# A change to a kernel

A Trainium2 kernel in Tile. Each change is traced through the code before it is run; then its result is given, and at the end why.

## The inputs

From the reference program:

~~~python
D_MODEL = 1024
BATCH = 1
SEQ = 256
DEPTH = 2
DEC_BATCH = 1
DEC_SEQ = 512
PAST_LEN = 128
HEAD_DIM = 64
BLOCK = 128
A_GROUPS = 8
A_WIDTH = A_GROUPS * HEAD_DIM
B_HEADS = 8
B_KV = 2
WINDOW = 128
C_HEADS = 8
C_KV = 2
ROPE_THETA = 10000.0
GRID_W = 64
N_BUCKETS = 32
MAX_DIST = 128
D_FF = 2816
CONV_W = 3
EPS = 1e-6
N_BRANCH = 3
BR_WIDTH = 512
A_IN = 2 * A_WIDTH
B_IN = (B_HEADS + 2 * B_KV) * HEAD_DIM
C_IN = (C_HEADS + 2 * C_KV) * HEAD_DIM
IN_WIDTH = A_IN + B_IN + C_IN
kernel_name = 'hybrid_gated_parallel_encoder'
f32 = jnp.float32
_drawn_inputs = setup_inputs
def setup_inputs(seed: int = 0) -> dict:
    key = jax.random.key(seed)
    ks = jax.random.split(key, 24)
    def nrm(k, shape, scale):
        return jax.random.normal(k, shape, f32) * scale
    L, D = DEPTH, D_MODEL
    return {
        'x_prompt': nrm(ks[0], (BATCH, SEQ, D), 1.0),
        'x_sample': nrm(ks[1], (DEC_BATCH, DEC_SEQ, D), 1.0),
        'rel_bias': nrm(ks[2], (N_BUCKETS, B_HEADS), 0.5),
        'norm1_g': 1.0 + nrm(ks[3], (L, D), 0.1),
        'w_in': nrm(ks[4], (L, D, IN_WIDTH), D ** -0.5),
        'ln_v_g': 1.0 + nrm(ks[5], (L, A_WIDTH), 0.1),
        'ln_v_b': nrm(ks[6], (L, A_WIDTH), 0.05),
        'w_spatial': nrm(ks[7], (L, A_GROUPS, BLOCK, BLOCK), BLOCK ** -0.5),
        'b_spatial': 1.0 + nrm(ks[8], (L, A_GROUPS, BLOCK), 0.1),
        'sink': nrm(ks[9], (L, B_HEADS), 0.5),
        'q_norm_g': 1.0 + nrm(ks[10], (L, HEAD_DIM), 0.1),
        'k_norm_g': 1.0 + nrm(ks[11], (L, HEAD_DIM), 0.1),
        'w_gate': nrm(ks[12], (L, D, N_BRANCH * D), D ** -0.5),
        'b_gate': nrm(ks[13], (L, N_BRANCH * D), 0.05),
        'w_branch': nrm(ks[14], (L, N_BRANCH, BR_WIDTH, D), BR_WIDTH ** -0.5),
        'w_out': nrm(ks[15], (L, D, D), D ** -0.5),
        'norm2_g': 1.0 + nrm(ks[16], (L, D), 0.1),
        'w_up': nrm(ks[17], (L, D, 2 * D_FF), D ** -0.5),
        'conv_w': nrm(ks[18], (L, CONV_W, 2 * D_FF), CONV_W ** -0.5),
        'conv_b': nrm(ks[19], (L, 2 * D_FF), 0.05),
        'w_down': nrm(ks[20], (L, D_FF, D), D_FF ** -0.5),
        'final_g': 1.0 + nrm(ks[21], (D,), 0.1),
    }
def setup_inputs(seed=0):
    import zlib
    import numpy as np
    out = dict(_drawn_inputs(seed))
    spreads = {}
    factors = {'sink': 8.0, 'q_norm_g': 6.487, 'k_norm_g': 6.817, 'b_gate': 4.066}
    for name, (base, spread) in spreads.items():
        noise = np.random.default_rng([zlib.crc32(name.encode()), seed]).standard_normal(out[name].shape)
        drawn = base * np.exp(spread * noise) if base else spread * noise
        out[name] = __import__('jax').numpy.asarray(drawn.astype(out[name].dtype))
    for name, factor in factors.items():
        out[name] = (out[name] * factor).astype(out[name].dtype)
    return out
~~~

## The kernel

This version passes the check below. Parts that the changes do not touch are left out, as marked.

~~~python
import math
from contextlib import ExitStack, contextmanager
import numpy as np
import concourse.bass as bass
import concourse.tile as tile
from concourse import mybir
from concourse._compat import with_exitstack
F32 = mybir.dt.float32
F32R = mybir.dt.float32r
AF = mybir.ActivationFunctionType
ALU = mybir.AluOpType
AX = mybir.AxisListType
PSUM = bass.MemoryType.PSUM
DRAM = bass.MemoryType.DRAM
P = 128
D = 1024
KD = D // P
S0, S1 = 512, 256
T = S0 + S1
NT = T // P
DEPTH = 2
HD = 64
WINDOW = 128
N_BUCKETS = 32
MAX_DIST = 128
GRID_W = 64
D_FF = 2816
NJ = D_FF // P
FFC = [(0, 6), (6, 6), (12, 5), (17, 5)]
HT = T // 2
HW = T + 3
EPS = 1e-6
BIG = 1e30
SEQS = ((0, 4), (4, 2))
VN1, VN2, VBG, VCW, VCB, VBS, VSK, VFG = 0, 8, 16, 40, 172, 216, 224, 232
NV = 240
def plan():
    r = []
    for l in range(DEPTH):
# ... lines 40 to 43 left out
        r += [("in", l, 1024 + 128 * m) for m in range(4)]
        def gb(n):
            o = []
            for mp in range(4):
                o += [("gate", l, n, 2 * mp), ("gate", l, n, 2 * mp + 1), ("br", l, n, mp)]
            return o
        r += gb(0)
        for c in (1792 + 512, 1792, 1792 + 256):
            r += [("in2", l, c, s) for s in (0, 1)]
        r += gb(1) + gb(2)
        r += [("out", l, m) for m in range(KD)]
        for s in ffn_steps(l):
            if s[0] == "pc":
                r.append(("pc", l, s[1], s[2]))
            elif s[0] in ("dp", "dd"):
                r.append(("down", l, s[1], s[2]))
    return r
def ffn_steps(l):
    r = []
    for c, (j0, nj) in enumerate(FFC):
        for g in range(j0, j0 + nj):
            mid = g > j0
            r.append(("pc", g, "P1"))
            r += [("pc", g - 1, "P4")] * mid
            r.append(("pc", g, "P2"))
            r += [("pc", g - 1, "P3")] * mid
            r += [("pc", g, q) for q in ("P6", "P5", "P7")]
        cuts = (0, HT, T)
        if l == DEPTH - 1 and c == len(FFC) - 1:
            cuts = (0, S0)
        r.append(("dp", c, 0, cuts))
        r += [("pc", j0 + nj - 1, q) for q in ("P4", "P3")]
        r += [("dp", c, m, cuts) for m in (1, 2)]
        r += [("df", c, m, cuts) for m in range(3)]
        r += [("dd", c, m, cuts) for m in range(3, KD)]
        if l == DEPTH - 1 and c == len(FFC) - 1:
            r += [("dd", c, m, (S0, T)) for m in range(KD)]
    return r
def chunk_len(e):
    return FFC[e[2]][1] * P if e[0] == "down" else 1024
def loads():
    r = []
    for j, e in enumerate(plan()):
        if e[0] != "pc":
            r.append(("plain", j, e))
        elif e[3] == "P1":
            r += [("y", j, e), ("x", j, e)]
    return r
@with_exitstack
def encoder_kernel(ctx, tc, x_d, w_d, vec_d, ln_d, rope_d, gqk_d, oneh_d, relb_d, mask_d, id_d, y_d):
    nc = tc.nc
    PE, ACT, DVE, POOL = nc.tensor, nc.scalar, nc.vector, nc.gpsimd
    const = ctx.enter_context(tc.tile_pool(name="const", bufs=1))
    up = ctx.enter_context(tc.tile_pool(name="units", bufs=23))
    pp = ctx.enter_context(tc.tile_pool(name="pages", bufs=7))
    wraw = ctx.enter_context(tc.tile_pool(name="wraw", bufs=2))
    whl = ctx.enter_context(tc.tile_pool(name="whl", bufs=3))
    sm = ctx.enter_context(tc.tile_pool(name="small", bufs=6))
    psd = ctx.enter_context(tc.tile_pool(name="psd", bufs=1, space=PSUM))
    dram = ctx.enter_context(tc.tile_pool(name="dram", bufs=1, space=DRAM))
    cnt = [0]
    def nm(s):
        cnt[0] += 1
        return f"{s}{cnt[0]}"
    def unit(dt=F32R):
        return up.tile([P, 2, T], dt, tag="u", name=nm("u"))
    def page(w=T, dt=F32):
        return pp.tile([P, w], dt, tag="pg", name=nm("pg"))
    ph = {}
    @contextmanager
    def phase(name):
        ffn = name == "ffn"
        with ExitStack() as es:
            ph["sb"] = es.enter_context(tc.tile_pool(name=nm(name), bufs=1, reuse_waits="tile"))
            ph["ps"] = es.enter_context(tc.tile_pool(name=nm("ps" + name), bufs=1, space=PSUM, reuse_waits="tile"))
            ph["ns"], ph["nd"] = (2, 3) if ffn else (4, 2)
            yield
            turn["d"] = 0
    def side(w=T):
        return ph["sb"].tile([P, w], F32, tag="sd", name=nm("sd"), bufs=3)
    turn = {"d": 0}
    def dps(i=None):
        i = turn["d"] if i is None else i
        turn["d"] = (i + 1) % ph["nd"]
        return (ph["ps"] if i == 2 else psd).tile([P, 2, 512], F32, tag=f"d{i}", name=nm("d"))
    def sps():
        return ph["ps"].tile([P, 512], F32, tag="s", name=nm("s"), bufs=ph["ns"])
    def small(w):
        return sm.tile([P, w], F32, tag=f"sm{w}", name=nm("sm"))
    def h2(ap):
        return ap.rearrange("p (h n) -> p h n", h=2)
    def fl(ap):
        return ap.bitcast(F32)
    ident = const.tile([P, P], F32, name="ident")
    identr = const.tile([P, P], F32R, name="identr")
    ones = const.tile([P, P], F32, name="ones")
    neghalf = const.tile([P, 24], F32, name="neghalf")
    zero = const.tile([P, 1], F32, name="zero")
    PL = plan()
    class Stream:
        def __init__(self):
            self.raw = {}
            self.hl = {}
            self.at = {}
            self.ns = 0
            self.pos = 0
            self.pend = []
            self.cur = None
            self.held = set()
            self.open = None
            self.live = {}
            self.q = {"w": [], "a": [], "b": []}
            for i, (kind, j, e) in enumerate(loads()):
                if kind == "x":
                    self.q["a"].append((i, e))
                    self.q["b"].append((i, e))
# ... lines 160 to 163 left out
            for j, e in enumerate(PL):
                if e[0] == "pc" and e[3] == "P1":
                    for k, f in ((-2, self.sum1), (-1, self.sum2), (0, self.sum3), (4, self.sum4)):
                        self.acts.setdefault(j + k, []).append((f, e[1], e[2]))
        def load(self):
            if not self.q["w"]:
                return
            i, j, e = self.q["w"].pop(0)
            n = chunk_len(e)
            t = wraw.tile([P, 1024], F32, tag="raw", name=nm("raw"))
            nc.sync.dma_start(out=t[:, :n], in_=w_d[i, :, :n])
            if e[0] == "pc":
                self.quarter[e[1], e[2], "12"] = t[:, 0:512]
                self.quarter[e[1], e[2], "22"] = t[:, 512:1024]
            else:
                self.raw[j] = t
        def quart(self, k, l):
            if not self.q[k] or self.q[k][0][1][1] != l:
                return
            i, e = self.q[k].pop(0)
            t = ph["sb"].tile([P, 512], F32, tag="q" + k, name=nm("q" + k))
            o = 0 if k == "a" else 512
            nc.sync.dma_start(out=t, in_=w_d[i, :, o:o + 512])
            self.quarter[e[1], e[2], "11" if k == "a" else "21"] = t
        def sum1(self, l, g):
            q = self.quarter
            t = q[l, g, "s1"] = ph["sb"].tile([P, 512], F32, tag="s1", name=nm("sg"))
            POOL.tensor_tensor(t, q[l, g, "21"], q[l, g, "22"], ALU.add)
        def sum2(self, l, g):
            q = self.quarter
            t = q[l, g, "s2"] = ph["sb"].tile([P, 512], F32, tag="s2", name=nm("sg"))
            POOL.tensor_tensor(t, q[l, g, "s1"], q[l, g, "11"], ALU.add)
        def sum3(self, l, g):
            q = self.quarter
            t = q[l, g, "21"]
            POOL.tensor_tensor(t, t, q[l, g, "11"], ALU.add)
            self.quart("a", l)
        def sum4(self, l, g):
            q = self.quarter
            t = q[l, g, "12"]
            POOL.tensor_tensor(t, t, q[l, g, "s2"], ALU.add)
        def pair(self):
            hi = whl.tile([P, 1024], F32R, tag="hi", name=nm("wh"))
            lo = whl.tile([P, 1024], F32R, tag="lo", name=nm("wl"))
            return hi, lo
        def split(self, parts=1):
            j = self.ns
            self.ns += 1
            e = PL[j]
            if e[0] == "pc":
                _, l, g, p = e
                t = self.quarter[l, g, {"P1": "11", "P2": "12", "P6": "s2", "P5": "s1", "P7": "21", "P4": "22", "P3": "12"}[p]]
                if self.open is None:
                    k = j
# ... lines 218 to 225 left out
                ACT.activation(h, t, AF.Copy)
                then = {"P7": lambda: self.quart("b", l), "P3": self.load}.get(p)
                self.pend.append((j, t, h, l2, then))
            else:
# ... lines 230 to 238 left out
            self.at[j] = k
            self.live.setdefault(k, set()).add(j)
            if parts > 1:
                w = n // parts
                return [self.part(t, hi, lo, i * w, i * w + w) for i in range(parts)]
        def part(self, t, hi, lo, a, b):
            def hi_f():
                ACT.activation(hi[:, a:b], t[:, a:b], AF.Copy)
            def lo_f():
                DVE.tensor_tensor(lo[:, a:b], t[:, a:b], fl(hi[:, a:b]), ALU.subtract)
            return hi_f, lo_f
        def flush(self):
            pend, self.pend = self.pend, []
            for _, t, hi, lo, then in pend:
                DVE.tensor_tensor(lo, t, fl(hi), ALU.subtract)
                if then:
                    then()
        def done(self, j):
            k = self.at[j]
            self.live[k].discard(j)
            if not self.live[k] and (self.open is None or self.open[0] != k):
                del self.live[k]
        def get(self, e, hold=False):
            j = self.pos
            assert PL[j] == e, (PL[j], e)
            self.pos += 1
            if self.cur is not None:
                self.done(self.cur)
            self.cur = None if hold else j
            if hold:
                self.held.add(j)
            for f, l, g in self.acts.pop(j, ()):
                f(l, g)
            self.ahead()
            if any(p[0] == j for p in self.pend):
                self.flush()
            return self.hl.pop(j)
        def drop(self, e):
            j = next(j for j in self.held if PL[j] == e)
            self.held.discard(j)
            self.done(j)
        def ahead(self):
            while self.ns < len(PL):
                piece = PL[self.ns][0] == "pc"
                if self.ns >= self.pos + (3 if piece else 2):
                    break
                if self.ns >= self.pos and not (piece and self.open) and len(self.live) > 2:
                    break
                self.split()
    W = Stream()
    bg = []
    credit = [0.0]
    def start_bg(gen, rate):
        bg.append((gen, rate))
    def pump():
        if not bg:
            return
        credit[0] += bg[0][1]
        while bg and credit[0] >= 1.0:
            credit[0] -= 1.0
            if next(bg[0][0], "end") == "end":
                bg.pop(0)
    def finish_bg(n=0):
        while len(bg) > n:
            if next(bg[0][0], "end") == "end":
                bg.pop(0)
    todo = []
    def tick():
        for t in todo:
            t[0] -= 1
        while todo and todo[0][0] <= 0:
            todo.pop(0)[1]()
    def later(n, fn):
        todo.append([n, fn])
        todo.sort(key=lambda t: t[0])
    def dense(ps, hi, lo, off, ks, xs, first, last, cuts=(0, 384, 768), mid=None):
        nk = len(ks)
        for i, (kw, kx) in enumerate(ks):
            wh = hi[:, off + kw[0]:off + kw[0] + P]
            wl = lo[:, off + kw[0]:off + kw[0] + P]
            xh, xl = xs[kx][:, 0], xs[kx][:, 1]
            for pi, (w, x) in enumerate(((wh, xh), (wh, xl), (wl, xh))):
                for h in range(len(cuts) - 1):
                    a, b = cuts[h], cuts[h + 1]
                    PE.matmul(
                        out=ps[:, h, 0:b - a], lhsT=w, rhs=x[:, a:b],
                        start=first and i == 0 and pi == 0,
                        stop=last and i == nk - 1 and pi == 2,
                    )
            if mid is not None and i == 3:
                mid()
            if i == min(2, nk - 1):
                W.flush()
            pump()
            tick()
        W.ahead()
    def kidx(n, stride=P):
        return [((k * stride,), k) for k in range(n)]
    st = {}
    def load_consts():
        DVE.memset(ones, 1.0)
        DVE.memset(zero, 0.0)
        DVE.memset(neghalf, -0.5)
        POOL.dma_start(out=ident, in_=id_d)
    def bias_table():
        oh = page(512)
        rb = small(8)
        mk = page(512)
        POOL.dma_start(out=oh[0:32, :], in_=oneh_d)
        POOL.dma_start(out=rb[0:32, :], in_=relb_d)
        POOL.dma_start(out=mk[0:8, :], in_=mask_d)
        ps = sps()
        PE.matmul(out=ps[0:8, :], lhsT=rb[0:32, 0:8], rhs=oh[0:32, :], start=True, stop=True)
        tb = page(512)
        DVE.scalar_tensor_tensor(tb[0:8, :], ps[0:8, :], -1.0, mk[0:8, :], ALU.mult, ALU.add)
        td = dram.tile([8, P, 512], F32, name="tab")
        POOL.dma_start(out=td, in_=tb[0:8, :].unsqueeze(1).broadcast_to([8, P, 512]))
        st["tab"] = td
    def load_vec(l):
        v = const.tile([P, NV], F32, tag="vec", name=nm("vec"), bufs=2)
        (nc.sync if l == 0 else POOL).dma_start(out=v, in_=vec_d[l])
        st["vec"] = v
    def derive_vec():
        v = st["vec"]
        hb = small(24)
        DVE.tensor_scalar(hb, v[:, VBG:VBG + 24], 0.5, None, ALU.mult)
        ns = small(8)
        DVE.tensor_scalar(ns, v[:, VSK:VSK + 8], -1.0, None, ALU.mult)
        st["hb"], st["ns"] = hb, ns
    def prep(x_ap, g, xu, k):
        ACT.activation(xu[:, 0], x_ap, AF.Identity, scale=g)
        DVE.scalar_tensor_tensor(xu[:, 1], x_ap, g, fl(xu[:, 0]), ALU.mult, ALU.subtract)
        if k is not None:
            sumsq(x_ap, k)
    def sumsq(x_ap, k, dve=False):
        n = x_ap.shape[-1]
        if k == 0:
            st["acc"] = page()[:, 0:n]
            ACT.activation(st["acc"], x_ap, AF.Square)
        else:
            sq = page()[:, 0:n]
            ACT.activation(sq, x_ap, AF.Square)
            eng = DVE if dve or k == KD - 1 else POOL
            eng.tensor_tensor(st["acc"], st["acc"], sq, ALU.add)
    def rstd_tok(n=NT):
        acc = st.pop("acc")
        ps = sps()
        for t in range(n):
            PE.matmul(out=ps[:, 2 * t:2 * t + 2], lhsT=acc[:, t * P:(t + 1) * P], rhs=ones[:, 0:2],
                      start=True, stop=True)
        m = small(6)[:, 0:n]
        DVE.tensor_scalar(m, ps[:, 0:2 * n].rearrange("p (t o) -> p t o", o=2)[:, :, 0], 1.0 / D, EPS,
                          ALU.mult, ALU.add)
        r = small(6)
        POOL.tensor_tensor(r[:, 0:n], m, neghalf[:, 0:n], ALU.pow)
        st["rt"] = r
    def rstd_bc(n=NT, gap=False):
        r = st["rt"]
        bc = page(776) if gap else page()
        if gap:
            POOL.memset(bc[:, 513:514], 0.0)
        for a, b in ((0, min(n, 4)), (4, n)):
            if a >= b:
                continue
            ps = sps()
            for t in range(a, b):
                dg = sm.tile([P, P], F32, tag="dg", name=nm("dg"), bufs=2)
# ... lines 406 to 408 left out
            ACT.activation(bc[:, o + a * P:o + b * P], ps[:, 0:(b - a) * P], AF.Copy)
        st["bcg" if gap else "bc"] = bc
    def dense_tok(e0, e1, xs, evac, mid=None, kouter=False):
        d = [dps(0), dps(1)]
        outs = [d[t // 4][:, (t % 4) // 2, (t % 2) * 256:(t % 2) * 256 + 256] for t in range(NT)]
        for s, e in enumerate((e0, e1)):
            hi, lo = W.get(e)
            order = [(kk, t) for t in range(NT) for kk in range(4)]
            if kouter and s == 0:
                order = [(kk, t) for kk in range(4) for t in range(NT)]
            for i, (kk, t) in enumerate(order):
# ... lines 420 to 423 left out
                for pi, (x, w) in enumerate(((xh, wh), (xh, wl), (xl, wh))):
                    PE.matmul(out=outs[t], lhsT=x, rhs=w, start=k == 0 and pi == 0 and t % 2 == 0,
                              stop=k == KD - 1 and pi == 2, skip_group_check=True)
                if i == 5:
                    W.flush()
                if i == 11 and s == 1 and mid is not None:
                    mid()
                if i == 14:
                    W.ahead()
                if i % 3 == 2:
                    pump()
                if k == KD - 1 and t in (3, 5):
                    for q in range(0 if t == 3 else 4, t + 1):
                        evac(q, outs[q])
    def layer_mixers(l, xs):
# ... lines 439 to 441 left out
        def view(us, t, c):
            return us[c].rearrange("p h (t n) -> p h t n", t=3)[:, t // 3, t % 3, :]
        lng, lnb = page(512), page(512)
        POOL.dma_start(out=lng, in_=bass.AP(ln_d.tensor, ln_d.offset + (2 * l) * 512, [[0, P], [1, 512]]))
        POOL.dma_start(out=lnb, in_=bass.AP(ln_d.tensor, ln_d.offset + (2 * l + 1) * 512, [[0, P], [1, 512]]))
        stats = sm.tile([P, NT, 2, 6], F32, tag="st", name=nm("st"), bufs=1)
        mv = sm.tile([P, NT, 2], F32, tag="mv", name=nm("mv"), bufs=1)
        for c in range(2):
            def evac_v(t, o):
                ACT.activation(view(vv, t, c), o, AF.Gelu_apprx_tanh, scale=st["rt"][:, t:t + 1])
                DVE.bn_stats(stats[:, t, c, :], view(vv, t, c))
# ... lines 453 to 464 left out
        def a_side():
            for t in range(NT):
                DVE.bn_aggr(mv[:, t, :], stats[:, t].rearrange("p a b -> p (a b)"))
            var = small(6)
            DVE.tensor_scalar(var, mv[:, :, 1], EPS, None, ALU.add)
            rv = small(6)
            POOL.tensor_tensor(rv, var, neghalf[:, 0:6], ALU.pow)
            yield
            for cc in range(2):
# ... lines 474 to 510 left out
        def to_hl(u, ps, a, b):
            ACT.activation(u[:, 0, a:b], ps, AF.Copy)
            DVE.tensor_tensor(u[:, 1, a:b], ps, fl(u[:, 0, a:b]), ALU.subtract)
        def tr6(srcs, idn, fn):
            for a, b in ((0, 4), (4, 6)):
                ps = sps()
                for t in range(a, b):
                    o = ps[:, (t - a) * P:(t - a + 1) * P]
                    PE.transpose(o.bitcast(F32R) if idn is identr else o, srcs(t), idn)
                fn(ps[:, 0:(b - a) * P], a * P, b * P)
                yield
        bc = st["bc"]
        spw.append(W.get(("sp", l)))
        def proj(e, scale=1.0):
            hi, lo = W.get(e)
            ps = dps()
            dense(ps, hi, lo, 0, kidx(KD), xs, True, True)
            t = page()
            if scale == 1.0:
                DVE.tensor_tensor(h2(t), ps[:, :, 0:384], h2(bc), ALU.mult)
            else:
                DVE.scalar_tensor_tensor(h2(t), ps[:, :, 0:384], scale, h2(bc), ALU.mult, ALU.mult)
            return t
# ... lines 534 to 547 left out
        def vtr():
            yield from tr6(lambda t: vt[:, t * P:(t + 1) * P], ident,
                           lambda ps, a, b: ACT.activation(vtok[:, a:b], ps, AF.Copy))
# ... lines 551 to 562 left out
        def attention(qs, kbs, vtok, out, bias):
# ... lines 564 to 571 left out
            S = {}
            def fetch(i):
                if not bias or i > 3 or i in nbt:
                    return
                t = side()
                for e in range(2):
                    td = st["tab"]
                    POOL.dma_start(out=t[:, e * 384:(e + 1) * 384],
                                   in_=bass.AP(td.tensor, td.offset + (2 * i + e) * P * 512 + 127, [[511, P], [1, 384]]))
                nbt[i] = t
# ... lines 582 to 612 left out
            def stage_n(u, e):
                i, si, b0, nb, n, lo, hi = units[u]
                s = S[u]
                w = (hi - lo) * P
                su, rc = s["rs"][:, e:e + 1], s["rs"][:, 2 + e:3 + e]
                lg = s["lg"][:, e * 388:e * 388 + w] if bias else s["lg"][e][:, 0:w]
                DVE.reciprocal(rc, su)
                if e == 1 and not bias:
                    ACT.activation(lg, lg, AF.Copy, scale=rc)
                else:
                    DVE.tensor_scalar(lg, lg, rc, None, ALU.mult)
            def stage_b(u, e):
                i, si, b0, nb, n, lo, hi = units[u]
                s = S[u]
                w = (hi - lo) * P
                if e == 0:
                    s["pT"] = page() if bias else [side(512), page(512)]
                dst = s["pT"][:, e * 384:e * 384 + w] if bias else s["pT"][e][:, 0:w]
                lg = s["lg"][:, e * 388:e * 388 + w] if bias else s["lg"][e][:, 0:w]
                ps = sps()
                for b in range(hi - lo):
                    PE.transpose(ps[:, b * P:(b + 1) * P], lg[:, b * P:(b + 1) * P], ident)
                ACT.activation(dst, ps[:, 0:w], AF.Copy)
# ... lines 636 to 709 left out
        for g in range(2):
            POOL.dma_start(out=cs[:, g * 384:(g + 1) * 384], in_=rope_d[g])
        tab = []
        for g in range(2):
            gt = page()
            for s in range(2):
                POOL.dma_start(
                    out=gt[:, s * 384:(s + 1) * 384],
                    in_=bass.AP(gqk_d.tensor, gqk_d.offset + ((l * 2 + g) * 2 + s) * HD, [[0, P], [0, NT], [1, HD]]))
            DVE.scalar_tensor_tensor(gt, cs, -(HD ** -0.5) if g == 0 else 1.0, gt, ALU.mult, ALU.mult)
            tab.append(gt)
        def qknorm(z, nh, tb, cats, dst):
            n = nh * HD
            t1, t2 = (unit(F32).rearrange("p a b -> p (a b)")[:, 0:NT * n] for _ in range(2))
            def v4(u):
                return u.rearrange("p (t h d) -> p t h d", t=NT, d=HD)
            z4, t14, t24 = v4(z), v4(t1), v4(t2)
            ACT.activation(t2, z, AF.Square)
            yield
# ... lines 729 to 731 left out
            ss = small(24)[:, 0:NT * nh]
            DVE.tensor_reduce(ss, t2.rearrange("p (a d) -> p a d", d=HD), AX.X, ALU.add)
            DVE.tensor_scalar(ss, ss, 1.0 / HD, EPS, ALU.mult, ALU.add)
            rr = small(24)[:, 0:NT * nh]
            POOL.tensor_tensor(rr, ss, neghalf[:, 0:NT * nh], ALU.pow)
            yield
            for a in range(2):
# ... lines 739 to 741 left out
            yield
            DVE.tensor_tensor(t1, t1, t2, ALU.add)
            yield
            t13 = t1.rearrange("p (a d) -> p a d", d=HD)
            DVE.tensor_tensor(t13, t13, rr.unsqueeze(2).broadcast_to([P, NT * nh, HD]), ALU.mult)
            yield
# ... lines 748 to 758 left out
            for i, u4 in enumerate(us):
                if cats == "k":
                    for r in range(2):
                        DVE.tensor_tensor(u4[:, :, 1, r * HD:(r + 1) * HD], t14[:, :, i], fl(u4[:, :, 0, 0:HD]), ALU.subtract)
                else:
                    DVE.tensor_tensor(u4[:, :, :, HD:2 * HD], t14[:, :, 2 * i:2 * i + 2], fl(u4[:, :, :, 0:HD]), ALU.subtract)
                yield
            yield
            for u4 in us:
                u = unit()
                for e in range(2):
                    yield from tr6(lambda t: u4[:, t, e, :], identr,
                                   lambda ps, a, b: ACT.activation(u[:, e, a:b], ps, AF.Copy))
                dst.append(u)
        kc, qc = [], []
        def flat(u):
            return u.rearrange("p a b -> p (a b)")
        zk = page()
        vtc = page()
        def evac_kv(t, o):
            ACT.activation(zk[:, t * P:(t + 1) * P], o[:, 0:P], AF.Copy, scale=rt[:, t:t + 1])
            ACT.activation(vtc[:, t * P:(t + 1) * P], o[:, P:2 * P], AF.Copy, scale=rt[:, t:t + 1])
# ... lines 781 to 783 left out
        for c in range(2):
            z = flat(unit(F32))
            dense_tok(("in2", l, 1792 + 256 * c, 0), ("in2", l, 1792 + 256 * c, 1), xs,
                      lambda t, o: ACT.activation(z[:, t * 256:(t + 1) * 256], o, AF.Copy, scale=rt[:, t:t + 1]))
            start_bg(qknorm(z, 4, tab[0], "q", qc), BG_N)
        start_bg(attention(qc, kc, vtc, oc, False), BG_C)
# ... lines 790 to 792 left out
    def layer_out(l, mhl, x_src, x_mid):
# ... lines 794 to 796 left out
        xu = [unit(F32) for _ in range(4)]
        def fetch(i):
            for q in range(2):
                POOL.dma_start(out=xu[i][:, q], in_=x_src[2 * i + q])
        fetch(0)
        fetch(1)
        xs2 = []
        def h3(ap):
            return ap.rearrange("p (h n) -> p h n", h=2)
        def hl2(src, u, g, h):
            if isinstance(g, float):
                ACT.activation(u[:, h, 0], src, AF.Copy, scale=g)
            else:
                ACT.activation(u[:, h, 0], src, AF.Identity, scale=g)
            DVE.scalar_tensor_tensor(u[:, h, 1], src, g, fl(u[:, h, 0]), ALU.mult, ALU.subtract)
        def half():
            return unit().rearrange("p a b -> p (a b)").rearrange("p (w s n) -> p w s n", w=2, s=2)
        for i in range(4):
# ... lines 815 to 818 left out
            for q in range(2):
                m = 2 * i + q
                hi, lo = W.get(("out", l, m))
                ps = dps()
                dense(ps, hi, lo, 0, kidx(KD), mhl, True, True)
                xa = xu[i][:, q]
                g = vec[:, VN2 + m:VN2 + m + 1]
                DVE.tensor_tensor(h2(xa), ps[:, :, 0:384], h2(xa), ALU.add)
                if q == 0:
                    hl2(xa[:, 0:HT], ua, g, 0)
                    ACT.activation(xg, xa, AF.Identity, scale=g)
                    DVE.tensor_tensor(ta[:, 0:HT], xg[:, 0:HT], xg[:, HT:T], ALU.subtract)
                    hl2(ta[:, 0:HT], ua, 1.0, 1)
                else:
                    hl2(h3(xa), ub, g, slice(0, 2))
                    DVE.scalar_tensor_tensor(ta[:, HT:T], xa[:, HT:T], g, xg[:, HT:T], ALU.mult, ALU.subtract)
                    DVE.tensor_tensor(tb[:, 0:HT], ta[:, HT:T], xg[:, 0:HT], ALU.add)
                    DVE.scalar_tensor_tensor(tb[:, HT:T], xa[:, 0:HT], g, tb[:, 0:HT], ALU.mult, ALU.subtract)
                    hl2(h3(tb), un, -1.0, slice(0, 2))
                    hl2(ta[:, HT:T], ut, 1.0, i % 2)
                sumsq(xa, m)
                POOL.dma_start(out=x_mid[m], in_=xa)
            if i < 2:
                fetch(i + 2)
            xs2.append({"P1": ua[:, 0], "P2": ub[:, 0], "P6": un[:, 0], "P5": ua[:, 1], "P7": ut[:, i % 2],
                        "P4": un[:, 1], "P3": ub[:, 1]})
        return xs2
    def layer_ffn(l, xs2, x_mid, x_spill):
        vec = st["vec"]
        hbuf = []
        for i in range(2):
            b = up.tile([P, 2, HW], F32, tag="u", name=nm("u"))
            for c in (0, 513, 770):
                POOL.memset(b[:, :, c:c + 1], 0.0)
            hbuf.append(b)
        xs_next = []
        G = {}
        hs = {}
        def cw(i, ct):
            return vec[:, VCW + i * 44 + ct:VCW + i * 44 + ct + 1]
        def centre(h, ct):
            f = page(776)[:, 0:769]
            ACT.activation(f, h[:, 1:770], AF.Identity, scale=cw(1, ct), bias=vec[:, VCB + ct:VCB + ct + 1])
            return f
        def taps(f, h, ct):
            DVE.scalar_tensor_tensor(f, h[:, 0:769], cw(0, ct), f, ALU.mult, ALU.add)
            DVE.scalar_tensor_tensor(f, h[:, 2:771], cw(2, ct), f, ALU.mult, ALU.add)
        def scaled(h):
            POOL.tensor_tensor(h[:, 1:770], h[:, 1:770], st["bcg"][:, 1:770], ALU.mult)
        def conv_v(g):
            s = G[g]
            hv = s["h"][:, 1]
            scaled(hv)
            def c():
                s["fv"] = centre(hv, NJ + g)
            later(2, c)
            later(3, lambda: taps(s["fv"], hv, NJ + g))
        def conv_g(g):
            s = G[g]
            hg = s["h"][:, 0]
            scaled(hg)
            def c():
                s["fg"] = centre(hg, g)
            def si():
                ACT.activation(s["fg"], s["fg"], AF.Silu)
            def mu():
                POOL.tensor_tensor(s["fg"], s["fg"], s["fv"], ALU.mult)
            def hi():
                u = unit()
                f = s["fg"]
                for a, b, o in ((0, 512, 0), (512, 768, 1)):
                    ACT.activation(u[:, 0, a:b], f[:, a + o:b + o], AF.Copy)
                s["u"] = u
            def lo():
                u, f = s["u"], s["fg"]
                for a, b, o in ((0, 512, 0), (512, 768, 1)):
                    DVE.tensor_tensor(u[:, 1, a:b], f[:, a + o:b + o], fl(u[:, 0, a:b]), ALU.subtract)
                hs[g] = u
                del G[g]
            for n, f in ((2, c), (3, lambda: taps(s["fg"], hg, g)), (5, si), (6, mu), (8, hi), (9, lo)):
                later(n, f)
        RIGHT = ((1 + HT, 513, 0, 512 - HT), (514, 770, 512 - HT, HT))
        def piece(g, p):
            hi, lo = W.get(("pc", l, g, p))
            if p == "P1":
                G[g] = dict(d=dps(), h=hbuf[g % 2])
            s = G[g]
            h, d = s["h"], s["d"]
            o = d[:, 0 if p in ("P1", "P6", "P7", "P4") else 1, 0:HT]
            for kp in range(4):
                x = xs2[kp][p]
                w = slice(kp * P, kp * P + P)
                for pi, (a, b) in enumerate(((hi, 0), (hi, 1), (lo, 0))):
                    PE.matmul(out=o, lhsT=a[:, w], rhs=x[:, b], start=p in ("P1", "P2", "P5") and kp == 0 and pi == 0,
                              stop=kp == 3 and pi == 2, skip_group_check=True)
                if kp == 1:
                    W.flush()
                if kp % 2:
                    tick()
            hg, hv = h[:, 0], h[:, 1]
            if p == "P1":
                ACT.activation(hg[:, 1:1 + HT], o, AF.Copy)
            elif p == "P2":
                DVE.tensor_tensor(hg[:, 1:1 + HT], o, hg[:, 1:1 + HT], ALU.add)
            elif p == "P6":
                for a, b, c, e in RIGHT:
                    ACT.activation(hg[:, a:b], o[:, c:e], AF.Copy)
            elif p == "P7":
                for a, b, c, e in RIGHT:
                    ACT.activation(hv[:, a:b], o[:, c:e], AF.Copy)
                for a, b, c, e in RIGHT:
                    DVE.scalar_tensor_tensor(hv[:, a:b], d[:, 1, c:e], -1.0, hv[:, a:b], ALU.mult, ALU.subtract)
            elif p == "P4":
                ACT.activation(hv[:, 1:1 + HT], o, AF.Copy, scale=-1.0)
                conv_v(g)
            elif p == "P3":
                for a, b, c, e in RIGHT:
                    DVE.tensor_tensor(hg[:, a:b], o[:, c:e], hg[:, a:b], ALU.add)
                conv_g(g)
        D = {}
        def fetch(c, m):
            if (c, m) in D:
                return
            xa = page()
            nc.sync.dma_start(out=xa, in_=x_mid[m])
            D[c, m] = xa
        def evac(c, m, cuts, ps):
            last = c == len(FFC) - 1
            final_ = last and l == DEPTH - 1
            if final_:
                t0, t1 = cuts
                xa = st["xu"][m // 2][:, m % 2, t0:t1]
                DVE.tensor_tensor(xa, ps[:, 0, 0:t1 - t0], xa, ALU.add)
                sumsq(xa, m)
                if t0 and m == 2:
                    finish_bg()
                if m == KD - 1:
                    start_bg(final(st["xu"], t0, t1), 1.0)
                    if t0:
                        finish_bg()
                return
            xa = D.pop((c, m))
            DVE.tensor_tensor(h2(xa), ps[:, :, 0:384], h2(xa), ALU.add)
            nc.sync.dma_start(out=(x_spill if last else x_mid)[m], in_=xa)
            if last:
                u = unit()
                prep(xa, st["vec"][:, VN1 + m:VN1 + m + 1], u, m)
                xs_next.append(u)
        heads = {}
        for s in ffn_steps(l):
            if s[0] == "pc":
                piece(s[1], s[2])
                if s[1] == 0 and s[2] == "P6":
                    rstd_tok()
                elif s[1] == 0 and s[2] == "P7":
                    rstd_bc(gap=True)
                continue
            kind, c, m, cuts = s
            j0, nj = FFC[c]
            last = c == len(FFC) - 1
            final_ = last and l == DEPTH - 1
            if kind == "dp" and m == 0:
                if last and l < DEPTH - 1:
                    load_vec(l + 1)
                if final_:
                    st["xu"] = [unit(F32) for _ in range(4)]
                    for k in range(KD):
                        POOL.dma_start(out=st["xu"][k // 2][:, k % 2], in_=x_mid[k])
            if not final_ and kind != "df":
                fetch(c, m)
            ki = [(w, j0 + k) for w, k in kidx(nj)]
            if kind == "dp":
                hi, lo = W.get(("down", l, c, m), hold=True)
                ps = dps()
                dense(ps, hi, lo, 0, ki[:-1], hs, True, False, cuts=cuts)
                heads[m] = (ps, hi, lo)
                continue
            if kind == "df":
                ps, hi, lo = heads.pop(m)
                while j0 + nj - 1 not in hs:
                    tick()
                dense(ps, hi, lo, 0, ki[-1:], hs, False, True, cuts=cuts)
                W.drop(("down", l, c, m))
                W.ahead()
            else:
                hi, lo = W.get(("down", l, c, m))
                ps = dps()
                dense(ps, hi, lo, 0, ki, hs, True, True, cuts=cuts)
            evac(c, m, cuts, ps)
            if m == KD - 1 and not (final_ and cuts[0] == 0):
                for j in range(j0, j0 + nj):
                    del hs[j]
        return xs_next
    def final(xu, t0, t1):
        n = (t1 - t0) // P
        if t0 == 0:
            yield
            yield
        rstd_tok(n)
        if t0 == 0:
            yield
        yield
        rstd_bc(n)
        bc = st["bc"]
        yield
        for k in range(KD):
            xa = xu[k // 2][:, k % 2, t0:t1]
            DVE.scalar_tensor_tensor(xa, xa, st["vec"][:, VFG + k:VFG + k + 1], bc[:, 0:t1 - t0], ALU.mult, ALU.mult)
            nc.sync.dma_start(out=y_d[k, :, t0:t1], in_=xa)
            yield
    scope = ctx.enter_context(ExitStack())
    with tc.manual_schedule():
        scope.enter_context(phase("mix"))
        load_vec(0)
        load_consts()
        xu = [unit(F32) for _ in range(4)]
        nc.sync.dma_start(out=xu[0][:, 0], in_=x_d[0])
        W.load()
        for k in range(1, KD):
            nc.sync.dma_start(out=xu[k // 2][:, k % 2], in_=x_d[k])
            if k == 3:
                W.load()
        xs = []
        wu = page(512, F32R)
        DVE.tensor_scalar(wu, ones[:, 0:1].broadcast_to([P, 512]), 0.0, None, ALU.mult)
        wp = dps()
        for _ in range(WARM):
            PE.matmul(out=wp[:, 0], lhsT=wu[:, 0:P], rhs=wu, start=True, stop=True)
        parts = W.split(4)
        for k in range(KD):
            u = unit()
            if k < 4:
# ... lines 1051 to 1053 left out
                DVE.scalar_tensor_tensor(u[:, 1], xu[k // 2][:, k % 2], st["vec"][:, VN1 + k:VN1 + k + 1], fl(u[:, 0]),
                                         ALU.mult, ALU.subtract)
            else:
                prep(xu[k // 2][:, k % 2], st["vec"][:, VN1 + k:VN1 + k + 1], u, None)
# ... lines 1058 to 1063 left out
            if k > 2:
                sumsq(xu[(k - 3) // 2][:, (k - 3) % 2], k - 3, k % 2 == 0)
        for k in range(KD - 3, KD):
            sumsq(xu[k // 2][:, k % 2], k, True)
        del u, xu
        spill = [dram.tile([P, T], F32, name=f"sp{k}") for k in range(KD)]
        x_mid = [dram.tile([P, T], F32, name=f"xm{k}") for k in range(KD)]
        for l in range(DEPTH):
            mhl = layer_mixers(l, xs)
            scope.close()
            scope.enter_context(phase("ffn"))
            xs2 = layer_out(l, mhl, [x_d[k] for k in range(KD)] if l == 0 else spill, x_mid)
            xs = layer_ffn(l, xs2, x_mid, spill)
            scope.close()
            if l < DEPTH - 1:
                scope.enter_context(phase("mix"))
WARM = 16
_A0, _A1, _C, _B0, _B1 = ("a", 0, 0), ("a", 1, 0), ("c", 0, 2), ("b", 0, 1), ("b", 1, 1)
_N0, _N1 = ("n", 0, 0), ("n", 1, 0)
ORDER = (_A0, _B0, _N0, _A1, _C, _B1, _N1)
BG_A = 0.5
BG_N = 0.7
BG_B = 1.3
BG_C = 1.9
# ... lines 1088 to 1100 left out
def _rope():
    m = HD // 4
    inv = np.float32(10000.0) ** (-np.arange(m, dtype=np.float32) / np.float32(m))
    pos = np.concatenate([np.arange(S0), np.arange(S1)])
    row = (pos // GRID_W).astype(np.float32)[:, None] * inv[None, :]
    col = (pos % GRID_W).astype(np.float32)[:, None] * inv[None, :]
    a = np.concatenate([row, col], axis=1)
    c = np.concatenate([np.cos(a), np.cos(a)], axis=1)
    s = np.concatenate([-np.sin(a), np.sin(a)], axis=1)
    r = np.stack([c, s]).astype(np.float32).reshape(2, NT, P, HD).transpose(0, 2, 1, 3)
    return np.ascontiguousarray(r.reshape(2, P, NT * HD))
_PERM = np.r_[0:16, 32:48, 16:32, 48:64]
_SWAP = np.r_[32:64, 0:32]
def _pack(i):
# ... lines 1115 to 1120 left out
    w = np.zeros((len(ld), P, 1024), np.float32)
    for j, (kind, _, e) in enumerate(ld):
        k, l = e[0], e[1]
        if k == "pc":
            q = i["w_up"][l].reshape(4, 2, P, 2, NJ, P)[:, :, :, :, e[2]]
            for h in range(2):
                f = q[:, 1, :, h] if kind == "y" else q[:, 0, :, h]
                w[j, :, h * 512:h * 512 + 512] = f.transpose(1, 0, 2).reshape(P, 512)
            continue
# ... lines 1130 to 1139 left out
        elif k == "down":
            j0, n0 = FFC[e[2]]
            s = i["w_down"][l, j0 * P:(j0 + n0) * P, e[3] * P:(e[3] + 1) * P]
        else:
            w[j] = i["w_spatial"][l].transpose(2, 0, 1).reshape(P, 1024)
# ... lines 1145 to 1150 left out
        def put(o, a):
            a = a.reshape(-1, P).T
            v[l, :, o:o + a.shape[1]] = a
# ... lines 1154 to 1162 left out
def kernel(**inputs):
# ... lines 1164 to 1183 left out
    args = [nc.dram_tensor(k, v.shape, mybir.dt.from_np(v.dtype), kind="ExternalInput").ap() for k, v in arrays.items()]
    y_d = nc.dram_tensor("y_t", (KD, P, T), F32, kind="ExternalOutput").ap()
# ... lines 1186 to 1191 left out
~~~

## The check

Each version is built for the chip and then run in the instruction-level simulator with its race detector on. The run must end, and the outputs must be finite and agree with the reference within bounds. A version can fail by a data race, a semaphore race, a deadlock, NaN or inf, wrong values, a read of memory that it has not written, or a refusal by the build. The simulator fills memory that was never written with NaN and refuses most reads of bytes that still belong to an earlier tile. Tile gives a tile its slot at its first write; tiles of one tag take their slots in the order in which the code first writes them, while other ready work may be reordered; a deadlock over slots is found when the kernel is built.

## Change 1, to the kernel above

~~~diff
--- before.py
+++ after.py
@@ -116,18 +116,23 @@
         with ExitStack() as es:
             ph["sb"] = es.enter_context(tc.tile_pool(name=nm(name), bufs=1, reuse_waits="tile"))
             ph["ps"] = es.enter_context(tc.tile_pool(name=nm("ps" + name), bufs=1, space=PSUM, reuse_waits="tile"))
-            ph["ns"], ph["nd"] = (2, 3) if ffn else (4, 2)
+            ph["ffn"] = ffn
             yield
-            turn["d"] = 0
     def side(w=T):
         return ph["sb"].tile([P, w], F32, tag="sd", name=nm("sd"), bufs=3)
     turn = {"d": 0}
     def dps(i=None):
         i = turn["d"] if i is None else i
-        turn["d"] = (i + 1) % ph["nd"]
-        return (ph["ps"] if i == 2 else psd).tile([P, 2, 512], F32, tag=f"d{i}", name=nm("d"))
+        turn["d"] = 1 - i
+        return psd.tile([P, 2, 512], F32, tag=f"d{i}", name=nm("d"))
+    def gps(c):
+        return ph["ps"].tile([P, 512], F32, tag=c, name=nm(c), bufs=2)
     def sps():
-        return ph["ps"].tile([P, 512], F32, tag="s", name=nm("s"), bufs=ph["ns"])
+        if ph["ffn"]:
+            return dps()[:, 0]
+        return ph["ps"].tile([P, 512], F32, tag="s", name=nm("s"), bufs=4)
+    def banks(ps):
+        return ps if isinstance(ps, list) else [ps[:, 0], ps[:, 1]]
     def small(w):
         return sm.tile([P, w], F32, tag=f"sm{w}", name=nm("sm"))
     def h2(ap):
@@ -313,6 +318,7 @@
         todo.sort(key=lambda t: t[0])
     def dense(ps, hi, lo, off, ks, xs, first, last, cuts=(0, 384, 768), mid=None):
         nk = len(ks)
+        pb = banks(ps)
         for i, (kw, kx) in enumerate(ks):
             wh = hi[:, off + kw[0]:off + kw[0] + P]
             wl = lo[:, off + kw[0]:off + kw[0] + P]
@@ -321,7 +327,7 @@
                 for h in range(len(cuts) - 1):
                     a, b = cuts[h], cuts[h + 1]
                     PE.matmul(
-                        out=ps[:, h, 0:b - a], lhsT=w, rhs=x[:, a:b],
+                        out=pb[h][:, 0:b - a], lhsT=w, rhs=x[:, a:b],
                         start=first and i == 0 and pi == 0,
                         stop=last and i == nk - 1 and pi == 2,
                     )
@@ -846,7 +852,7 @@
     def layer_ffn(l, xs2, x_mid, x_spill):
         vec = st["vec"]
         hbuf = []
-        for i in range(2):
+        for i in range(3):
             b = up.tile([P, 2, HW], F32, tag="u", name=nm("u"))
             for c in (0, 513, 770):
                 POOL.memset(b[:, :, c:c + 1], 0.0)
@@ -863,26 +869,28 @@
         def taps(f, h, ct):
             DVE.scalar_tensor_tensor(f, h[:, 0:769], cw(0, ct), f, ALU.mult, ALU.add)
             DVE.scalar_tensor_tensor(f, h[:, 2:771], cw(2, ct), f, ALU.mult, ALU.add)
-        def scaled(h):
-            POOL.tensor_tensor(h[:, 1:770], h[:, 1:770], st["bcg"][:, 1:770], ALU.mult)
+        LAST = {j0 + nj - 1 for j0, nj in FFC}
+        def scaled(h, eng=POOL):
+            eng.tensor_tensor(h[:, 1:770], h[:, 1:770], st["bcg"][:, 1:770], ALU.mult)
         def conv_v(g):
             s = G[g]
             hv = s["h"][:, 1]
             scaled(hv)
             def c():
                 s["fv"] = centre(hv, NJ + g)
-            later(2, c)
-            later(3, lambda: taps(s["fv"], hv, NJ + g))
+            later(4, c)
+            later(6, lambda: taps(s["fv"], hv, NJ + g))
         def conv_g(g):
             s = G[g]
             hg = s["h"][:, 0]
-            scaled(hg)
+            end = g in LAST
+            scaled(hg, DVE if end else POOL)
             def c():
                 s["fg"] = centre(hg, g)
             def si():
                 ACT.activation(s["fg"], s["fg"], AF.Silu)
             def mu():
-                POOL.tensor_tensor(s["fg"], s["fg"], s["fv"], ALU.mult)
+                (DVE if end else POOL).tensor_tensor(s["fg"], s["fg"], s["fv"], ALU.mult)
             def hi():
                 u = unit()
                 f = s["fg"]
@@ -895,16 +903,17 @@
                     DVE.tensor_tensor(u[:, 1, a:b], f[:, a + o:b + o], fl(u[:, 0, a:b]), ALU.subtract)
                 hs[g] = u
                 del G[g]
-            for n, f in ((2, c), (3, lambda: taps(s["fg"], hg, g)), (5, si), (6, mu), (8, hi), (9, lo)):
+            for n, f in zip((1, 2, 4, 5, 6, 7) if end else (3, 5, 6, 7, 8, 9) if g + 1 in LAST else (4, 6, 9, 10, 13, 14),
+                            (c, lambda: taps(s["fg"], hg, g), si, mu, hi, lo)):
                 later(n, f)
         RIGHT = ((1 + HT, 513, 0, 512 - HT), (514, 770, 512 - HT, HT))
         def piece(g, p):
             hi, lo = W.get(("pc", l, g, p))
             if p == "P1":
-                G[g] = dict(d=dps(), h=hbuf[g % 2])
+                G[g] = dict(a=gps("ga"), b=gps("gb"), h=hbuf[g % 3])
             s = G[g]
-            h, d = s["h"], s["d"]
-            o = d[:, 0 if p in ("P1", "P6", "P7", "P4") else 1, 0:HT]
+            h = s["h"]
+            o = s["a" if p in ("P1", "P6", "P7", "P4") else "b"][:, 0:HT]
             for kp in range(4):
                 x = xs2[kp][p]
                 w = slice(kp * P, kp * P + P)
@@ -927,7 +936,7 @@
                 for a, b, c, e in RIGHT:
                     ACT.activation(hv[:, a:b], o[:, c:e], AF.Copy)
                 for a, b, c, e in RIGHT:
-                    DVE.scalar_tensor_tensor(hv[:, a:b], d[:, 1, c:e], -1.0, hv[:, a:b], ALU.mult, ALU.subtract)
+                    DVE.scalar_tensor_tensor(hv[:, a:b], s["b"][:, c:e], -1.0, hv[:, a:b], ALU.mult, ALU.subtract)
             elif p == "P4":
                 ACT.activation(hv[:, 1:1 + HT], o, AF.Copy, scale=-1.0)
                 conv_v(g)
@@ -936,9 +945,11 @@
                     DVE.tensor_tensor(hg[:, a:b], o[:, c:e], hg[:, a:b], ALU.add)
                 conv_g(g)
         D = {}
+        seen = set()
         def fetch(c, m):
-            if (c, m) in D:
+            if (c, m) in seen:
                 return
+            seen.add((c, m))
             xa = page()
             nc.sync.dma_start(out=xa, in_=x_mid[m])
             D[c, m] = xa
@@ -948,7 +959,7 @@
             if final_:
                 t0, t1 = cuts
                 xa = st["xu"][m // 2][:, m % 2, t0:t1]
-                DVE.tensor_tensor(xa, ps[:, 0, 0:t1 - t0], xa, ALU.add)
+                DVE.tensor_tensor(xa, banks(ps)[0][:, 0:t1 - t0], xa, ALU.add)
                 sumsq(xa, m)
                 if t0 and m == 2:
                     finish_bg()
@@ -958,7 +969,11 @@
                         finish_bg()
                 return
             xa = D.pop((c, m))
-            DVE.tensor_tensor(h2(xa), ps[:, :, 0:384], h2(xa), ALU.add)
+            if isinstance(ps, list):
+                for h in range(2):
+                    DVE.tensor_tensor(xa[:, h * HT:h * HT + HT], ps[h][:, 0:HT], xa[:, h * HT:h * HT + HT], ALU.add)
+            else:
+                DVE.tensor_tensor(h2(xa), ps[:, :, 0:384], h2(xa), ALU.add)
             nc.sync.dma_start(out=(x_spill if last else x_mid)[m], in_=xa)
             if last:
                 u = unit()
@@ -980,16 +995,18 @@
             if kind == "dp" and m == 0:
                 if last and l < DEPTH - 1:
                     load_vec(l + 1)
+            if kind == "dp" and m == 1:
                 if final_:
                     st["xu"] = [unit(F32) for _ in range(4)]
                     for k in range(KD):
                         POOL.dma_start(out=st["xu"][k // 2][:, k % 2], in_=x_mid[k])
             if not final_ and kind != "df":
-                fetch(c, m)
+                for k in range(m, min(m + 2, KD)):
+                    fetch(c, k)
             ki = [(w, j0 + k) for w, k in kidx(nj)]
             if kind == "dp":
                 hi, lo = W.get(("down", l, c, m), hold=True)
-                ps = dps()
+                ps = dps() if m < 2 else [gps("ga"), gps("gb")]
                 dense(ps, hi, lo, 0, ki[:-1], hs, True, False, cuts=cuts)
                 heads[m] = (ps, hi, lo)
                 continue
~~~

### Trace

1. The hunks, in order.
- `phase`: `ns`, `nd` and the `turn["d"] = 0` reset go, and `ph["ffn"]` is stored. `dps` alternates tags d0/d1 in `psd` (bufs=1, 2 banks each).
- `gps(c)`: tags ga/gb, bufs=2, one bank each. `sps` in the ffn phase returns `dps()[:, 0]`; in mix it keeps tag s with 4 slots. `banks` yields two 512-column views.
- `dense`: output is `pb[h][:, 0:b - a]`.
- `layer_ffn`: `hbuf` goes from 2 to 3 units.
- `conv_v`, `conv_g`: new tick delays, with DVE in place of POOL for each chunk's last g.
- `piece`: separate a/b bank tiles, `hbuf[g % 3]`, and the P7 operand becomes `s["b"]`.
- `fetch`: a `seen` set and one-ahead prefetch. `evac` handles a list. The `st["xu"]` fill moves to dp m=1, and dp m=2 takes ga/gb.

2. PSUM space. `psd` holds 2 × 2 = 4 banks. Mix adds 4 s banks, making 8; ffn adds 2 ga + 2 gb, also 8. The Trainium skill's PSUM page gives 8 banks per partition, so it fits exactly.

3. Does splitting d into a and b break accumulation? Bank a gets P1 (start), P6, P7, P4. Bank b gets P2 (start), P5 (start), P3. Each is a full bank with M=128, so a start clears only its own bank. P1(g+1) precedes P4(g), and the two ga slots keep both tiles live. P1(g+2) follows P4(g) and its ACT read. This closes.

4. dp m=2 takes a ga and a gb after the last P3. Bank a of g-1 was read at its P4, so a slot comes free; the next chunk's P1 takes the other. In the last chunk's (0, 512) cut only `pb[0]` is written, and `evac` reads only `banks(ps)[0]`. No unwritten read arises.

5. Units: is 23 enough? `xs2` names ua, ub and un for four i and ut indexed by `i % 2`. The allocations are left out, but that indexing suggests 12 + 2 = 14. With 3 hbuf and 6 hs that is 23. The xu fill now follows P4 and P3 of g=21 in code, after the last xs2 readers. No excess is shown.

6. Python order of hs: does dp m=0 find its entries? For nj=5, the g before the last gets delays (3,5,6,7,8,9). After its P3 come P6, P5, P7 (6 ticks), then dp's i=0,1,2 (3 ticks): 9 ticks, and `hs[g]` is set just before i=3 reads it. For nj=6 the read is at i=4, after 10 ticks. For earlier g the delay is 14, and P6, P5, P7, P1, P4, P2, P3 give 14. For the last g, which is read only at df, the delay is 7, and dp m=1 and m=2 give 8 ticks (nj=5) or 10 (nj=6) first; `while j0 + nj - 1 not in hs: tick()` is only a guard.

7. fv before mu: conv_v runs at P4, with its taps 6 ticks later. For the last g, conv_g follows 2 ticks later and mu at 5 more, so 7. For others, conv_g is 4 ticks after P4 and mu falls at 11 or later. Closed by the sorted `todo`.

8. Pages: at dp m=2, bcg, x0..x3, fv and fg make 7 of 7. At df, fv and fg are finished before `evac` allocates acc and sq. No overrun is found. `seen` stops a popped tile from being fetched again.

9. `sps` in ffn now shares d0/d1 with the dense outputs. Where is it called? `rstd_tok` at g=0 P6 and `rstd_bc(gap=True)` at P7 run between pieces, with no dense tile open; layer_out's evacuations are already written. These close.

10. `final` is different, because it is a background generator pumped inside `dense`. At layer 1, `evac` for m=7 with cuts (0, 512) runs `start_bg(final(st["xu"], t0, t1), 1.0)`. The next step is ("dd", 4, 0, (512, 768)), with nj=5, so `dense` runs five k steps and five pumps.

11. Nexts of `final` with t0=0: the first and second end at the two opening yields. The third runs `rstd_tok(4)`, the fourth reaches the plain `yield`, and the fifth runs `rstd_bc(4)`. The rate is 1.0, so five pumps give at least five nexts; leftover credit can only make them earlier. Both `sps` calls therefore fall inside the dense of m=0.

12. Tags: call m=0's tile dX, so `turn` becomes 1-X. `rstd_tok` takes d(1-X), whose earlier tile (m=7) has its `evac` already written, and `turn` becomes X. `rstd_bc` then takes dX. The open tile dX still has a reader to come: `DVE.tensor_tensor(xa, banks(ps)[0]..., xa, ALU.add)`, called only after `dense` returns. With bufs=1 there is no second dX slot. Before the change `sps` had its own tag s, so this overlap is new, and either parity of X gives it.

13. Could that only be a delay? The new dX tile's first write is a PE instruction placed before the old tile's evacuation in code. It needs the old tile's release, which waits for that DVE add. If leftover credit pulled the fifth next to the fourth pump, the PE write would also stand before the dense's own i=4 matmuls, which the evacuation needs: a closed cycle. The Trainium skill's TensorE page has matmuls starting and completing in program order.

14. At the fifth pump the i=4 matmuls are already ahead on PE, so DVE could in principle evacuate. But `rstd_bc` writes four `dg` tiles (t=0..3) from `bufs=2`. The third needs PE to have read the first, and PE waits for dX. If DVE writes `dg`, its third `dg` stands ahead of the evacuation and the cycle closes. Lines 406 to 408, which would name that engine, are left out. The kernel is also under `tc.manual_schedule()`; an order kept as coded meets the slot request before the release. At the fifth pump a `dg` engine other than DVE would escape, since DVE could then run the evacuation while PE waits.

15. Other `sps` uses: `final` for t0=512 is finished by `finish_bg()` in `evac`, after the dense and its add, so d0 and d1 are free. The removed `turn` reset only shifts parity.

16. Weighing: arithmetic, shapes, unit and page counts and tick order close. The one fault is the second `sps` in a five-step dense reclaiming the single-slot tag of the tile that dense still holds. The forecast is a deadlock over PSUM slots, most likely found at build. The remaining doubt is the unseen `dg` engine and how strictly the order is kept.

Verdict before the run: it deadlocks (chance of passing: 14 in 100).

### Result

The version deadlocked.

~~~text
DeadlockException: Deadlock detected!
Tile d3096_22647 (needed by I-22650, InstMatmult from kernel.py::413) is waiting for a slot of tag 'd1' of pool 'psd' (bufs=1); all of that tag's slots are held by d3090_22618.
Tile dg3099_22654 (needed by I-22655, InstTensorScalarPtr from kernel.py::412) is waiting for a slot of tag 'dg' of pool 'small' (bufs=2); all of that tag's slots are held by dg3097_22648, dg3098_22651.
If the tiles on a line above must be live at the same time, raise bufs= for their tag or give some of them another tag.
  line 1203, in kernel: with tile.TileContext(nc) as tc:
~~~

## Trying a fix

Steps 12 to 14 found it: `d3096` is the tile of `rstd_bc`, waiting for the `d1` slot that the open dense tile `d3090` holds; `dg3099` waits behind `dg3097` and `dg3098`. `sps` needs a bank that no dense output holds; `ga` has two.

~~~diff
--- before.py
+++ after.py
@@ -130,5 +130,5 @@
     def sps():
         if ph["ffn"]:
-            return dps()[:, 0]
+            return gps("ga")
         return ph["ps"].tile([P, 512], F32, tag="s", name=nm("s"), bufs=4)
     def banks(ps):
~~~

In `final`, every earlier `ga` tile has its reader already written, so no slot waits on the open dense. At g=0 one `ga` slot stays with the piece and the statistics tiles pass through the other, each read before the next is written. PSUM stays at 8 banks and `turn` no longer moves inside a dense. The remaining risk is a fault in pages, units or tick order that this deadlock hid. Chance of passing: 85 in 100.

The patched version passed the check.

The run confirms that this patched version builds and agrees with the reference, though it was not run on a chip. The patch cures the fault for the check. It gives up the d0/d1 alternation of the helpers: in `rstd_bc(gap=True)` two `ga` tiles must pass through the one slot that g=0 leaves. The message puts the waiting matmul at line 413. The hunks before it add six lines, so this is line 407 of the first version, which is left out but lies inside `rstd_bc`. A third `dg` tile rules out the call of `final` with t0=512, where n=2, and the call at g=0 has too many tiles named between it and the last dense tile of `layer_out` for the numbers 3090 and 3096. So `d3096` is the tile of `final` with t0=0, and `d3090`, two `dps` calls earlier on the same tag, is the open dense's.

## Why change 1 failed

The rule that decides the case: a tag with one slot cannot be written again before the last reader of its tile, and that wait closes into a cycle once the reader stands behind work that waits for the new write, here the third `dg`. It comes from the message and the code. Before the change `sps` had its own tag `s`, with two slots in the ffn phase, so the helpers of `final` never asked for a slot of the dense outputs.

On a chip. The build stops while the instructions are being ordered, so no program exists and nothing reaches a chip.

The trace in hindsight. Steps 10 to 12 decided it, and step 14 found the second link, the `dg` tiles; the message prints both waits.

Step 10 misnumbers the chunk: `FFC` has four entries, so the step is `("dd", 3, 0, (512, 768))`. Its nj=5 and its five pumps hold, so the forecast is not affected.

The failing run settles the parity as X = 1 and shows that no reordering rescued the build. It leaves the `dg` engine unprinted, as step 14 marked. Step 5's unit count rested on the partly left-out `layer_out`; the patched version passed with the same units.

To carry over. When a helper's PSUM tile is moved onto a bufs=1 tag shared with an accumulator, list every caller, including generators pumped inside the accumulation loop. Count whether a call lands on the open tile's tag before that tile's reader is written.
